# A change to a kernel

A Trainium2 kernel in raw Bass. Each change is traced through the code before it is run; then its result is given, and at the end why.

## The inputs

From the reference program:

~~~python
D_MODEL = 1024
BATCH = 1
SEQ = 256
DEPTH = 2
N_MIXERS = 2
N_MAMBA = (DEPTH + 1) // 2
N_MOBA = DEPTH // 2
SSM_EXPAND = 2
SSM_D_INNER = SSM_EXPAND * D_MODEL
SSM_HEAD_DIM = 64
SSM_HEADS = SSM_D_INNER // SSM_HEAD_DIM
SSM_GROUPS = 8
SSM_HEADS_PER_GROUP = SSM_HEADS // SSM_GROUPS
SSM_STATE = 128
SSM_CONV = 4
SSM_CHUNK = 256
SSM_CONV_DIM = SSM_D_INNER + 2 * SSM_GROUPS * SSM_STATE
SSM_IN_DIM = SSM_D_INNER + SSM_CONV_DIM + SSM_HEADS
ATTN_HEAD_DIM = 64
ATTN_HEADS = D_MODEL // ATTN_HEAD_DIM
MOBA_BLOCK = 256
MOBA_TOPK = 3
MOBA_Q_CHUNK = 16
ALIBI_MAX_BIAS = 8.0
D_FF = 2816
RMS_EPS = 1e-6
N_A_LAYERS = (DEPTH + 1) // 2
N_B_LAYERS = DEPTH // 2
Q_BLOCK = 128
SB_HEADS = 16
SB_HEAD_DIM = D_MODEL // SB_HEADS
DSA_HEADS = 16
DSA_LATENT = 128
DSA_V_DIM = D_MODEL // DSA_HEADS
IDX_HEADS = 8
IDX_DIM = 64
TOPK_MAX = 256
DSA_IN = DSA_HEADS * DSA_LATENT + DSA_LATENT + IDX_HEADS * IDX_DIM + IDX_DIM + IDX_HEADS
NUM_BUCKETS = 32
MAX_DISTANCE = 128
CONV_W = 3
def setup_inputs(seed=0):
    out = dict(first_inputs(seed))
    for name, value in second_inputs(seed + 1).items():
        if name != "x":
            out[name + "_2"] = value
    return out
def setup_inputs(seed=0):
    import zlib
    import numpy as np
    out = dict(_drawn_inputs(seed))
    spreads = {}
    factors = {'ssm_conv_b': 6.287,
     'ssm_d': 5.198,
     'ssm_norm_w': 3.286,
     'ada_b_2': 3.425,
     'norm_mix_2': 3.035,
     'norm_ffn_2': 2.69,
     'dsa_q_norm_2': 8.0,
     'dsa_k_norm_2': 8.0,
     'ffn_conv_b_2': 8.0}
    for name, (base, spread) in spreads.items():
        noise = np.random.default_rng([zlib.crc32(name.encode()), seed]).standard_normal(out[name].shape)
        drawn = base * np.exp(spread * noise) if base else spread * noise
        out[name] = __import__('jax').numpy.asarray(drawn.astype(out[name].dtype))
    for name, factor in factors.items():
        out[name] = (out[name] * factor).astype(out[name].dtype)
    return out
~~~

## The kernel

This version passes the check below. Parts that the changes do not touch are left out, as marked.

~~~python
from contextlib import ExitStack
import numpy as np
import concourse.bass as bass
from concourse import mybir
F32 = mybir.dt.float32
F32R = mybir.dt.float32r
BF16 = mybir.dt.bfloat16
ALU = mybir.AluOpType
ACT = mybir.ActivationFunctionType
AX = mybir.AxisListType
P = 128
T = 256
D = 1024
KT = D // P
DFF = 2816
HD = 64
NFB = DFF // 256
# ... lines 18 to 25 left out
RESCALED = 6
# ... lines 27 to 35 left out
STAGES = ["ffn", "mamba", "ffn", "ffn", "moba", "ffn", "sb", "cffn", "dsa", "cffn"]
NJOB = len(STAGES)
GROUP_HEADS = 4
GROUPS = {"ffn": NFB, "cffn": NFB, "mamba": 8, "moba": 4, "sb": 4, "dsa": 4}
NBLK = {"ffn": 3 * NFB, "cffn": 3 * NFB, "mamba": 32, "moba": 16, "sb": 16, "dsa": 15}
# ... lines 41 to 52 left out
PARAMS, NPARAM = offsets(PARAM_COLS)
# ... lines 54 to 57 left out
def constants():
# ... lines 59 to 74 left out
    put("fold", p % 32 == c % 32)
# ... lines 76 to 83 left out
    put("onehot", np.arange(32)[:, None] == bucket[None, :])
    return out
def score_bank(kind, i):
# ... lines 87 to 92 stand in the diff
        for q in range(16):
            out.append(("item", 16 * (job - 1) + q))
            if q == 1:
                out, held = out + held, []
        out += [("fold", (job, 0)), ("fold", (job, 1))]
        held = [("fold", (job, 2)), ("fold", (job, 3))]
# ... lines 99 to 105 left out
    for st in MODS_OF:
# ... lines 107 to 116 left out
class Plan:
    def __init__(self, stages):
# ... lines 119 to 123 left out
        for st, kind in enumerate(stages):
# ... lines 125 to 130 left out
            for st in range(len(stages)):
                self.base[name].setdefault(st, 0)
            self.base[name][len(stages)] = total[name]
# ... lines 134 to 143 stand in the diff
            out |= {"silu": g, "mul": g, "ahi": g, "alo": g}
        if kind == "cffn":
            out |= {"cid": 2 * g, "tap1": 2 * g, "tap2": 2 * g}
        if kind == "mamba":
# ... lines 148 to 151 left out
        if kind in ("moba", "sb", "dsa"):
            out |= {"sc": 4 * g, "qev": g, "lg": 4 * g, "ptp": 4 * g, "ptc": 4 * g, "pv": 2 * g,
                    "ahi": 2 * g, "alo": 2 * g}
        if kind in ("moba", "sb"):
            out |= {"kev": g, "vev": g}
        if kind in ("moba", "dsa"):
            out |= {"mx": 4 * g, "nm": 4 * g, "ex": 4 * g, "rc": 4 * g, "prs": 4 * g}
        if kind == "sb":
            out |= {"ab": 4 * g, "ea": 4 * g, "la": 4 * g, "lk": 4 * g, "prb": 4 * g, "arg": 4 * g}
        if kind == "dsa":
            out |= {"bm": g - 1, "qev2": g, "pre": 3, "wir": 1, "wic": 1, "wip": 1, "relp": 1, "wiv": 1, "relv": 1, "ix": 8, "rel": 8,
                    "isc": 10, "top": 32, "msk": 2, "ksq": 1, "kss": 1, "klr": 2, "gkq": 1, "kn": 1,
                    "ltp": 1, "ltc": 1, "qsq": 2 * g, "qss": g, "qlr": 2 * g, "ol": 2 * g, "olc": 2 * g, "wu": g}
        return out
class Steps:
    def __init__(self, eng, plan, sems):
        self.eng, self.plan, self.sems = eng, plan, sems
        self.trips = 1
    def loop(self, a, b):
        self.trips = b - a
        with self.eng.Fori(a, b) as i:
            yield i
        self.trips = 1
    def inc(self, name, ins):
        ins.then_inc(self.sems[name], 1)
        self.plan.tally[name] = self.plan.tally.get(name, 0) + self.trips
        return ins
    def wait(self, name, st, i=0, a=0, b=0):
        v = self.plan.base[name][st] + b + 1
        v = i * a + v if a else v
        if isinstance(v, int) and v <= 0:
            return
        self.eng.wait_ge(self.sems[name], v)
    def block(self, st, i=0, a=0, b=0):
        return self.plan.first[st] + b + i * a
def build(nc, weights, mods, params, consts, xin, out, stages=None):
    stages = stages or STAGES
    plan = Plan(stages)
    NST = len(stages)
    with ExitStack() as ctx:
        def sb(name, shape, dt=F32):
            return ctx.enter_context(nc.sbuf_tensor(name, shape, dt))
# ... lines 194 to 200 left out
        h_hi = sb("h_hi", [P, KT, T], F32R)
# ... lines 202 to 205 left out
        def h_lo(kk):
            return h_lo_rest[:, kk - 1, :] if kk else h_lo_first[:, :]
        work = sb("work", [P, KT * T])
        work3 = work[:, :].rearrange("p (k t) -> p k t", k=KT)
# ... lines 210 to 212 left out
        modv = sb("modv", [P, NJOB, 24])
# ... lines 214 to 220 left out
        rstd = sb("rstd", [P, T])
# ... lines 222 to 232 left out
        bank = [ctx.enter_context(nc.psum_tensor(f"bank{n}", [P, 512], F32)) for n in range(8)]
        scratch = nc.dram_tensor("scratch", (16, 384), F32, kind="Internal").ap()
        biases = nc.dram_tensor("biases", (P, 16, T), F32, kind="Internal").ap()
        def sem(name):
            return ctx.enter_context(nc.semaphore("s_" + name))
        sems = {n: sem(n) for n in list(plan.total) + ["blk", "whi", "wlo", "macc", "const", "cact", "xst", "late", "mo", "go", "gmods", "half", "half_lo", "part"]}
# ... lines 239 to 274 left out
        sqa = view(3840, 2, T)
# ... lines 276 to 287 left out
        S = work[:, 0:1536].rearrange("p (h c) -> p h c", h=4)
# ... lines 289 to 304 left out
        block = ctx.enter_context(nc.Block())
        @block.sync
        def _(eng):
            k = Steps(eng, plan, sems)
            for n in range(KT - 2):
                if n >= 4:
                    eng.wait_ge(sems["mo"], n - 3)
                eng.dma_start(first_mod[n % 4], mods[n][:, 0:2048]).then_inc(s_mo[n % 4], 16)
# ... lines 313 to 316 left out
            for n, (chunk, c) in enumerate(LATE_MODS):
                eng.wait_ge(sems["mo"], chunk - 3)
                eng.dma_start(first_mod[chunk % 4][:, c], mods[chunk][:, c]).then_inc(s_late_mod[n], 16)
# ... lines 320 to 328 left out
            def load_mod(q):
                if q < 16 * (NST - 1):
# ... lines 331 to 335 left out
                    if q in HELD and q % 4 < 2:
                        k.wait("fold", 2, b=2 + q % 4)
                    eng.dma_start(modw[q % 4], mods[KT + q // 2][:, half * 1536:(half + 1) * 1536]).then_inc(s_modw[q % 4], 16)
# ... lines 339 to 356 left out
            for m in range(KT):
                eng.wait_ge(sems["xup"], plan.base["xup"][NST - 1] + m + 1)
# ... lines 359 to 361 left out
        def _(eng):
            k = Steps(eng, plan, sems)
# ... lines 364 to 381 left out
            def gate_weights(rnd):
# ... lines 383 to 386 left out
                for n in range(4):
                    eng.dma_start(gatew[:, n, :], mods[4 * rnd + n][:, 2048:3072]).then_inc(s_gate, 16)
            def split(st, i=0, a=0, b=0):
                g = k.block(st, i, a, b + AHEAD)
                if g >= plan.nblk:
# ... lines 392 to 398 left out
                k.wait(name[0], st, i, a, b)
                return k.inc(name[1], eng.activation(out_, out_, ACT.Exp, scale=-0.5))
            def norm(st):
# ... lines 402 to 410 stand in the diff
                    if final:
                        k.inc("sq", eng.activation(sq2[:, m, :], x[:, m, :], ACT.Square, scale=par_("gfin", m, 1)))
                if st == 0:
                    first_split()
                k.wait("ss", st)
                if not final:
                    rs(rstd[:, :], bank[6][:, 0:T], 1.0 / D, eps_c, ("ln", "rstd"), st)
                else:
                    k.inc("ln", eng.activation(rstd[:, :], bank[6][:, 0:T], ACT.Ln, bias=eps_c, scale=1.0 / D))
                    k.wait("ln", st)
                    k.inc("ms2", eng.activation(rstd2, rstd[:, :], ACT.Exp, scale=-1.0))
                    k.inc("rstd", eng.activation(rstd[:, :], rstd[:, :], ACT.Exp, scale=-0.5))
                    k.wait("ms2", st, b=1)
                    rs(rstd2, rstd2, 1.0 / D, eps_c, ("ln", "rstd"), st, b=1)
                for m in range(KT):
                    k.wait("t", st, b=m)
                    k.inc("hhi", eng.activation(h_hi[:, m, :], work3[:, m, :], ACT.Identity,
                                                bias=modv[:, st, m:m + 1]))
# ... lines 429 to 431 left out
            def ffn(st):
                def gate(i, a, b):
                    split(st, i, a, b)
                    eng.wait_ge(sems["blk"], k.block(st, i, a, b) + 1)
# ... lines 436 to 442 left out
                def hi(i, a, b):
                    final = i == NFB - 1
                    if (a or b) and not final:
                        eng.wait_ge(sems["blk"], k.block(st, i, a, b) + 1)
# ... lines 447 to 460 left out
            def cffn(st):
# ... lines 462 to 472 left out
                def gate(i, a, b):
                    split(st, i, a, b)
                    eng.wait_ge(sems["blk"], k.block(st, i, a, b) + 1)
                    taps(i, 0)
                def up(i, a, b):
# ... lines 478 to 480 left out
                    eng.wait_ge(sems["blk"], k.block(st, i, a, b) + 1)
                    taps(i, 1)
                def hi(i, a, b):
                    final = i == NFB - 1
                    if (a or b) and not final:
                        eng.wait_ge(sems["blk"], k.block(st, i, a, b) + 1)
# ... lines 487 to 499 left out
            def done(st, i, a, b):
                eng.wait_ge(sems["blk"], k.block(st, i, a, b) + 1)
            def mamba(st):
# ... lines 503 to 573 left out
            def heads(st, kind):
# ... lines 575 to 601 left out
                def pt(i, h):
                    if h % 2 == 0:
                        k.wait("pv", st, i, 2, -2 + h // 2 - 1)
                    if kind == "sb":
                        k.wait("arg", st, i, 4, h - 4)
# ... lines 607 to 630 left out
                def body(i, a, b, more):
# ... lines 632 to 636 left out
                    if kind == "dsa":
                        k.wait("qev", st, i, 1, 0)
# ... lines 639 to 644 left out
                    if kind == "dsa":
                        evac("qev2", Q[:, 2:4, :], bank[5])
                        k.wait("qev2", st, i, 1, 0)
# ... lines 648 to 660 left out
                        k.wait("qss", st, i, 1, 0)
# ... lines 662 to 709 left out
            def sparse_front(st):
                two = dict(a=2)
# ... lines 712 to 750 left out
        def _(eng):
            k = Steps(eng, plan, sems)
# ... lines 753 to 767 left out
            def late_split(st, part):
                g, c = plan.first[st] + 1, (slice(0, 1536), slice(1536, 2048))[part]
                eng.wait_ge(sems["whi"], g + 1)
                eng.tensor_tensor(w_lo[g % NW][:, c], raw[g % NRAW][:, c], w_hi[g % NW][:, c],
                                  ALU.subtract).then_inc(sems[("part", "wlo")[part]], 1)
            def first_split(part):
                c = (slice(0, 1024), slice(1024, 2048))[part]
                eng.wait_ge(sems[("half", "whi")[part]], 1)
                eng.tensor_tensor(w_lo[0][:, c], raw[0][:, c], w_hi[0][:, c],
                                  ALU.subtract).then_inc(sems[("half_lo", "wlo")[part]], 1)
            def fold(j, n):
# ... lines 779 to 785 left out
                else:
                    k.wait("fold", j, b=n - 2)
                    k.inc("fold", eng.tensor_reduce(folded[j % 3][:, f],
                                                    flat.rearrange("p (b c) -> p b c", c=32), AX.X, ALU.add))
# ... lines 790 to 799 left out
            def item(q):
                m, c = macc[:, 1536 * (q % 2):1536 * (q % 2 + 1)], cact[:, KT + q // 2:KT + q // 2 + 1]
                eng.wait_ge(s_modw[q % 4], 16 * (q // 4) + 16)
                if q % 16 < 2:
                    if q < 2:
                        k.wait("mods", 0)
                    else:
                        k.wait("fold", q // 16, b=q % 2)
# ... lines 808 to 822 left out
            def first_gate_fold(n):
# ... lines 824 to 826 left out
                else:
                    eng.tensor_reduce(gfold, gtr.rearrange("p (b c) -> p b c", c=32), AX.X,
                                      ALU.add).then_inc(sems["go"], 1)
# ... lines 830 to 836 left out
            def modulation(st):
                k.wait("mods", st)
                mv = modv[:, st, :]
                if st:
                    ins = tiles(st, 0, 24, 0)
                else:
                    eng.wait_ge(s_head, 16)
                    ins = eng.tensor_tensor(mv[:, 0:16], bank[7][:, 0:16], par_("modb", 0, 16), ALU.add)
                ins.then_inc(sems["xst"], 1)
                eng.wait_ge(sems["xst"], 2 * st + 1)
                if st and stages[st] == "ffn":
                    eng.tensor_scalar(mv[:, 16:24], mv[:, 16:24], 0.5, None, ALU.mult)
                eng.tensor_scalar(gs[:, st, :], mv[:, 8:16], 1.0, None, ALU.add).then_inc(sems["xst"], 1)
                eng.wait_ge(sems["xst"], 2 * st + 2)
                k.inc("modv", eng.tensor_tensor(gs[:, st, :], gs[:, st, :], par_("g", 8 * st, 8), ALU.mult))
            def norm(st):
                final = st == RESCALED
                r = rstd[:, :]
                if not final:
                    k.wait("rstd", st)
                else:
# ... lines 858 to 860 left out
                    k.wait("rstd", st, b=1)
# ... lines 862 to 865 left out
                k.wait("modv", st)
# ... lines 867 to 872 left out
                for m in range(KT):
                    k.wait("hhi", st, b=m)
                    k.inc("hlo", eng.scalar_tensor_tensor(
                        out=h_lo(m), in0=work3[:, m, :], scalar=modv[:, st, m:m + 1],
                        in1=h_hi[:, m, :], op0=ALU.add, op1=ALU.subtract))
                if st:
                    late_split(st, 1)
                if final:
                    for m in range(KT):
                        k.inc("xfin", eng.scalar_tensor_tensor(
                            out=x[:, m, :], in0=x[:, m, :], scalar=par_("gfin", m, 1), in1=rstd[:, :],
# ... lines 884 to 886 left out
            def residual(st):
                if st == 0:
# ... lines 889 to 891 left out
                    eng.tensor_scalar(modv[:, 0, 16:24], modv[:, 0, 16:24], 0.5, None,
                                      ALU.mult).then_inc(sems["go"], 1)
                    eng.wait_ge(sems["go"], KT + 4)
                token = stages[st] == "mamba"
# ... lines 896 to 919 stand in the diff
                        half = bank[two[0] // 2][:, :].rearrange("p (a t) -> p a t", a=2)
                        k.inc("xr", eng.tensor_tensor(work3[:, two[0]:two[0] + 2, :], half,
                                                      r2.unsqueeze(1).to_broadcast([P, 2, T]), ALU.mult))
                        k.wait("xr", st, b=two[0] // 2)
                    for m in two:
# ... lines 925 to 931 stand in the diff
            def ffn(st):
                def gate(i, a, b):
                    split(st, i, a, b)
                def up(i, a, b):
                    split(st, i, a, b)
                    eng.wait_ge(sems["blk"], k.block(st, i, a, b) + 1)
# ... lines 938 to 941 left out
                def lo(i):
                    final = i == NFB - 1
                    k.wait("ahi", st, i, 1, 0)
# ... lines 945 to 950 stand in the diff
                up(0, 0, 1)
                lo(0)
                for n in range(1, NFB):
# ... lines 954 to 961 left out
            def cffn(st):
# ... lines 963 to 965 left out
                def taps(i, up):
                    b, dst = bank[5 if up else 4], cu if up else cg
                    k.wait("cid", st, i, 2, up)
                    for tap, name in ((1, "tap1"), (0, "tap2")):
# ... lines 970 to 972 left out
                        for m in range(2):
                            ins = eng.scalar_tensor_tensor(
                                out=dst[:, m, lag:T], in0=b[:, m * T:(m + 1) * T - lag],
                                scalar=cw(i, 22 * up + m, tap), in1=dst[:, m, lag:T], op0=ALU.mult, op1=ALU.add)
# ... lines 977 to 987 left out
                def lo(i):
                    final = i == NFB - 1
                    k.wait("ahi", st, i, 1, 0)
# ... lines 991 to 997 stand in the diff
                        split(st, i, a, b)
                        lo(i)
                gate(0, 0, 0)
                up(0, 0, 1)
                lo(0)
                for n in range(1, NFB):
# ... lines 1004 to 1009 left out
            def mamba(st):
                two = dict(a=2)
                k.inc("sq0", eng.memset(sqa, 0.0))
# ... lines 1013 to 1042 left out
                def cum():
# ... lines 1044 to 1049 left out
                    lo = slice(32, 64)
# ... lines 1051 to 1089 left out
                def lo(i):
# ... lines 1091 to 1150 left out
            def heads(st, kind):
# ... lines 1152 to 1195 left out
                def arg(i, h):
                    if kind == "sb":
                        k.wait("ptp", st, i, 4, h - 4)
                        k.inc("arg", eng.tensor_tensor(S[:, h, :], S[:, h, :], bank[7 - h % 2][:, 0:384], ALU.subtract))
# ... lines 1200 to 1204 left out
                def mask_bias(i):
# ... lines 1206 to 1208 left out
                    for c0, c1, bb in ((0, 128, 128), (128, 384, 0)):
                        ins = eng.tensor_tensor(masked[:, :, c0:c1], bias[:, :, bb:bb + c1 - c0],
                                                maskb[:, c0:c1].unsqueeze(1).to_broadcast([P, 4, c1 - c0]), ALU.add)
# ... lines 1212 to 1221 stand in the diff
                        if more:
                            out_lo(i, 0)
                            out_lo(i, 1)
                            if i < n - 1:
                                split(st, i, a, b + 2)
                    else:
                        split(st, i, a, b + 2)
                        if more:
                            out_lo(i, 0)
                            arg(i, 2)
                            arg(i, 3)
                            out_lo(i, 1)
                    softmax(i, 0)
                    for h in range(4):
# ... lines 1236 to 1239 left out
                        if h == 3 and kind == "sb" and i == n - 1:
                            arg(n, 0)
                        finish(i, h)
                    if kind == "moba" and more:
# ... lines 1244 to 1265 left out
            def sparse_front(st):
# ... lines 1267 to 1305 left out
                k.inc("msk", eng.tensor_tensor(maskb, isc, con_("causal"), ALU.add))
            programs = {"ffn": ffn, "cffn": cffn, "mamba": mamba, "moba": lambda st: heads(st, "moba"),
                        "sb": lambda st: heads(st, "sb"), "dsa": lambda st: heads(st, "dsa")}
            eng.wait_ge(sems["cact"], 1)
            for n in range(KT - 2):
# ... lines 1311 to 1313 left out
                else:
                    eng.wait_ge(sems["mo"], n)
                    ins = eng.scalar_tensor_tensor(out=macc[:, 0:2048], in0=first_mod[n % 4], scalar=cact[:, n:n + 1],
                                                   in1=macc[:, 0:2048], op0=ALU.mult, op1=ALU.add)
                ins.then_inc(sems["mo"], 1)
            for n, (chunk, cols) in enumerate(LATE_MODS):
                eng.wait_ge(s_late_mod[n], 16)
                eng.wait_ge(sems["mo"], KT - 2 + n)
                for c in (slice(512, 1024), slice(0, 512)) if n == 3 else (cols,):
                    eng.scalar_tensor_tensor(out=macc[:, c], in0=first_mod[chunk % 4][:, c],
                                             scalar=cact[:, chunk:chunk + 1], in1=macc[:, c],
                                             op0=ALU.mult, op1=ALU.add).then_inc(sems["mo"], 1)
            first_split(0)
            modulation(0)
# ... lines 1328 to 1336 stand in the diff
            def begin(st, i, a, b):
                if st == 0 and isinstance(i, int) and i == 0 and b == 0:
                    eng.wait_ge(sems["half_lo"], 1)
                elif st == 0 and isinstance(i, int) and i == 0 and b == 1:
                    eng.wait_ge(sems["whi"], k.block(0, b=1) + 1)
                elif st and isinstance(i, int) and i == 0 and b == 1:
                    eng.wait_ge(sems["part"], st)
                else:
                    eng.wait_ge(sems["wlo"], k.block(st, i, a, b) + 1)
                s = k.block(st, 0 if a % NW == 0 else i, a, b) % NW
# ... lines 1347 to 1351 left out
            def gemm(dst, st, i=0, a=0, b=0, tokens=False, first=False, between=None):
                hi, lo = [w.rearrange("p (k n) -> p k n", k=KT) for w in begin(st, i, a, b)]
                both = [(m, slice(m * P, (m + 1) * P), dst[:, m * T:(m + 1) * T]) for m in range(2)]
                if first:
                    for kk in range(KT):
                        k.wait("hhi", st, b=kk)
                        for m, part, d in both:
                            eng.matmul(d, hi[:, kk, part], h_hi[:, kk, :], start=kk == m == 0, stop=False,
# ... lines 1360 to 1363 left out
                    for kk in range(0 if st else KT):
                        if kk == 4:
                            eng.wait_ge(sems["wlo"], 1)
                        for m, part, d in both:
                            eng.matmul(d, lo[:, kk, part], h_hi[:, kk, :], start=False, stop=False,
                                       skip_group_check=True)
                    for kk in range(KT):
                        k.wait("hlo", st, b=kk)
                        for m, part, d in both:
                            mm = eng.matmul(d, hi[:, kk, part], h_lo(kk), start=False, stop=kk == KT - 1,
                                            skip_group_check=True)
                elif st == 0 and isinstance(i, int) and i == 0 and b == 1:
                    for kk in range(KT):
                        for m, part, d in both:
                            eng.matmul(d, hi[:, kk, part], h_lo(kk), start=kk == m == 0, stop=False,
                                       skip_group_check=True)
                            eng.matmul(d, hi[:, kk, part], h_hi[:, kk, :], start=False, stop=False,
                                       skip_group_check=True)
                    eng.wait_ge(sems["wlo"], k.block(0, b=1) + 1)
                    for kk in range(KT):
                        for m, part, d in both:
                            mm = eng.matmul(d, lo[:, kk, part], h_hi[:, kk, :], start=False, stop=kk == KT - 1,
                                            skip_group_check=True)
                else:
                    for m, part, d in both:
                        if m and between:
                            between()
# ... lines 1391 to 1397 stand in the diff
                                eng.matmul(d, hi[:, kk, part], h_lo(kk), start=True, stop=False)
                                eng.matmul(d, hi[:, kk, part], h_hi[:, kk, :], start=False, stop=False)
                                eng.matmul(d, lo[:, kk, part], h_hi[:, kk, :], start=False, stop=False)
                            else:
                                mm = three(d, hi[:, kk, part], lo[:, kk, part], h_hi[:, kk, :], h_lo(kk),
                                           kk == 0, kk == KT - 1)
                mm.then_inc(sems["blk"], 1)
            def gemm_out(st, i=0, a=0, b=0, ready=None, fresh=False):
                hi, lo = [w.rearrange("p (k n) -> p k n", k=2) for w in begin(st, i, a, b)]
                for kk in range(2):
                    ready(kk)
                    for m in range(KT):
                        part = slice(m * P, (m + 1) * P)
                        mm = three(acc(m), hi[:, kk, part], lo[:, kk, part], a_hi[:, kk, :], a_lo[:, kk, :],
                                   fresh and kk == m % 2 == 0, False, True)
                mm.then_inc(sems["blk"], 1)
            def first_modulation():
# ... lines 1415 to 1418 left out
                k.inc("mods", mm)
            def modulation(st):
                k.wait("fold", st, b=3)
                k.wait("modv", st - 1)
                k.inc("mods", eng.matmul(bank[7][:, 0:96], con_("fold"), folded[st % 3][:, 0:96], start=True, stop=True))
            def squares(st, pair):
                final = st == RESCALED
                for m in (2 * pair, 2 * pair + 1):
                    for r in range(2 if final else 1):
                        k.wait("sq", st, b=(2 * m + r) if final else m)
                        mm = eng.matmul(bank[6][:, r * T:(r + 1) * T], con_("ones"), (sq2 if r else work3)[:, m, :],
                                        start=m == r == 0, stop=m == KT - 1, skip_group_check=True)
                if pair == 3:
# ... lines 1432 to 1438 stand in the diff
                            m, b = what
                            k.wait("sqa", st, b=2 * b + r if kinds == 2 else b)
                        else:
                            m = what
                            k.wait("sq", st, b=2 * m + r if kinds == 2 else m)
                        mm = eng.matmul(bank[6][:, r * T:(r + 1) * T], con_("ones"), (sq2 if r else work3)[:, m, :],
                                        start=n == r == 0, stop=n == len(order) - 1, skip_group_check=True)
                k.inc("ss", mm)
            def fill(st):
                hi = begin(st, 0, 0, 0)[0].rearrange("p (k n) -> p k n", k=KT)
                for n in range(FILL.get(st, 14)):
                    eng.matmul(bank[5][:, 0:T], hi[:, n % KT, 0:P], hi[:, n % KT, :], start=True, stop=True)
            def norm(st):
                if st == 0:
                    for pair in range(4):
                        squares(0, pair)
                    for m in range(2):
                        eng.matmul(bank[5][:, 0:T], con_("ones"), work3[:, m, :], start=True, stop=True)
                    first_modulation()
            def ffn(st):
                kind = stages[st]
                free4, per4, free5, per5 = ("silu", 1, "mul", 1) if kind == "ffn" else ("tap2", 2, "tap2", 2)
# ... lines 1461 to 1475 left out
                for i in k.loop(2, NFB - 1):
                    gate(i, 3, -1)
                    up(i, 3, 0)
                    down(i, 3, 1)
# ... lines 1480 to 1485 stand in the diff
                hi, lo = [w.rearrange("p (k n) -> p k n", k=2) for w in begin(st, 0, 0, NBLK[stages[st]] - 1)]
                k.wait("alo", st, b=2 * GROUPS[stages[st]] - 2)
                for m in range(m0, m1):
                    part = slice(m * P, (m + 1) * P)
                    three(acc(m), hi[:, 0, part], lo[:, 0, part], a_hi[:, 0, :], a_lo[:, 0, :], False, False, True)
            def last(st, ready, early=0, token_squares=None):
                hi, lo = [w.rearrange("p (k n) -> p k n", k=2) for w in begin(st, 0, 0, NBLK[stages[st]] - 1)]
                ffn = stages[st] in ("ffn", "cffn")
                ahi, alo = (z_hi, z_lo) if ffn else (a_hi, a_lo)
                more = st + 1 < NST
                if st == 0:
                    eng.wait_ge(sems["const"], 1)
                    eng.wait_ge(sems["late"], 2)
# ... lines 1499 to 1519 stand in the diff
                    elif m == 7:
                        mm.then_inc(sems["blk"], 1)
                if more and not token:
                    summed_squares(st + 1)
                elif more:
# ... lines 1525 to 1529 left out
            def mamba(st):
                def timestep():
                    k.wait("rstd", st)
                    for kk in range(KT):
                        ws = slice(40 * kk, 40 * kk + 32)
                        mm = three(bank[6][0:32, 0:T], ws_hi[:, ws], ws_lo[:, ws], h_hi[:, kk, :], h_lo(kk),
# ... lines 1536 to 1612 left out
                n = GROUPS["mamba"]
# ... lines 1614 to 1618 left out
                def token_squares():
                    k.wait("yac", st, b=n - 1)
                    eng.matmul(bank[6][:, 0:T], ones, sqa[:, 0, :], start=True, stop=False)
                    k.inc("rs2p", eng.matmul(bank[6][:, 0:T], ones, sqa[:, 1, :], start=False, stop=True))
                k.wait("dec", st, b=4 * n - 1)
# ... lines 1624 to 1640 stand in the diff
                    elif kind == "sb":
# ... lines 1642 to 1651 stand in the diff
                        r, m = slice(HD * (h % 2), HD * (h % 2) + HD), h // 2
                        if kind == "moba":
                            eng.matmul(b[:, 0:P], Q[r, m, 0:P], KB[r, m, 0:P], start=True, stop=True)
                            mm = eng.matmul(b[:, P:384], Q[r, m, P:T], KB[r, m, :], start=True, stop=True)
                        elif kind == "sb":
                            eng.matmul(b[:, 0:T], KB[r, m, 0:P], Q[r, m, :], start=True, stop=True)
                            mm = eng.matmul(b[:, T:384], KB[r, m, P:T], Q[r, m, P:T], start=True, stop=True)
                        else:
                            if h == 3:
                                k.wait("qlr", st, i, 2, 1)
                            if i == 0:
                                k.wait("kn", st)
                            eng.matmul(b[:, 0:P], Q[:, h, 0:P], kn[:, 0:P], start=True, stop=False,
                                       skip_group_check=True)
                            mm = eng.matmul(b[:, P:384], Q[:, h, P:T], kn, start=False, stop=i > 0,
                                            skip_group_check=True)
                            if i == 0:
                                k.wait("msk", st, b=1)
                                mm = eng.matmul(b[:, 0:384], ident_b, maskb, start=False, stop=True,
                                                skip_group_check=True)
                        k.inc("sc", mm)
# ... lines 1673 to 1721 left out
                def body(i, a, b, more):
# ... lines 1723 to 1731 left out
                    if more:
                        k.wait("qev", st, i, 1, 0)
                        values(i, 0)
                        turn(i, 2)
                        turn(i, 3)
                    if kind == "dsa":
                        if more:
# ... lines 1739 to 1754 stand in the diff
                if kind == "dsa":
                    sparse_front(st)
                    body(0, 0, 3, False)
# ... lines 1758 to 1785 left out
                last(st, lambda: k.wait("alo", st, b=2 * n - 1), early=7 if kind == "dsa" else 4)
            def sparse_front(st):
                def index_scores(heads):
                    k.wait("pre", st, b=1 if heads[0] < 4 else 2)
# ... lines 1790 to 1796 left out
                k.wait("modv", st)
# ... lines 1798 to 1802 left out
                o, _ = PARAMS["relb"]
# ... lines 1804 to 1833 left out
def pack(inp):
# ... lines 1835 to 1849 left out
    def ffn(i, j):
# ... lines 1851 to 1856 left out
    def mamba():
# ... lines 1858 to 1878 left out
    mods = np.concatenate([f["mod_w"].reshape(6, D, 3 * D),
                           f["ada_w_2"].reshape(2, D, 2, 3 * D).transpose(0, 2, 1, 3).reshape(4, D, 3 * D)])
    mods = mods.reshape(NJOB * KT, P, 3 * D)
# ... lines 1882 to 1897 left out
    order = [t for g in range(8) for t in (2 * g, 2 * g + 1, 16 + g, 24 + g)]
# ... lines 1899 to 1921 left out
~~~

## The check

Each version is built for the chip and then run in the instruction-level simulator with its race detector on. The run must end, and the outputs must be finite and agree with the reference within bounds. A version can fail by a data race, a semaphore race, a deadlock, NaN or inf, wrong values, a read of memory that it has not written, or a refusal by the build. The simulator fills memory that was never written with NaN and refuses most reads of bytes that still belong to an earlier tile. The race detector takes semaphore waits and drains, with what follows from them, as order. Queue order serves between TensorE's matmuls and transposes, except in the row-tile case below; on another engine it does not order a compute instruction's write after an earlier compute instruction's read, whatever the distance. It also counts as data races, when nothing orders them, two engines on one PSUM bank and 32-partition quadrant, reads included; two matmuls from different row tiles of one tiling mode into one bank and quadrant; and two Pool instructions in which different Q7 cores both read or both write the same 16 partitions, the cores being counted from each operand's start partition. A wait on an engine's compute instruction covers its earlier compute instructions. Most reads of SBUF or PSUM bytes last written under another tensor's name are refused, padding included.

## Change 1, to the kernel above

~~~diff
--- before.py
+++ after.py
@@ -87,6 +87,12 @@
     if kind == "dsa":
         return 4, 6, 5, 7
     return (5, 6, 7, 4) if i else (4, 5, 6, 7)
+def out_order(st):
+    if st + 1 >= len(STAGES) or STAGES[st] == "mamba" or st + 1 == RESCALED:
+        return tuple(range(KT))
+    return 6, 0, 1, 2, 3, 4, 5, 7
+def six_first(st):
+    return out_order(st)[0] == 6
 def side_list(st):
     out, held = [], []
     for job in MODS_OF.get(st, ()):
@@ -134,10 +140,10 @@
         self.total = total
     def steps(self, st, kind):
         g = GROUPS[kind]
-        out = {"fold": 4 if st else 0, "mods": 1, "modv": 1, "pair": 3, "xup": 8, "sq": 8, "ss": 1, "ln": 1, "rstd": 1,
+        out = {"fold": 4 if st else 0, "mods": 1, "modv": 1, "pair": 4 if six_first(st) else 3, "xup": 8, "sq": 8, "ss": 1, "ln": 1, "rstd": 1,
                "t": 8, "hhi": 8, "hlo": 8, "ahi": 0, "alo": 0}
         if st and self.stages[st - 1] != "mamba":
-            out |= {"sqa": 4 if st == RESCALED else 3}
+            out |= {"sqa": 4 if st == RESCALED else 5}
         if st == RESCALED:
             out |= {"sq": 16, "ln": 2, "rstd": 2, "ms2": 4, "xfin": 8}
         if kind in ("ffn", "cffn"):
@@ -402,9 +408,9 @@
                 if st == 0 or stages[st - 1] in ("ffn", "cffn"):
                     eng.preload_act_table_set(EXP_LN)
                 final = st == RESCALED
-                for m in range(KT):
+                for n, m in enumerate(out_order(st - 1) if st else range(KT)):
                     if st:
-                        k.wait("xup", st - 1, b=m)
+                        k.wait("xup", st - 1, b=n)
                     elif m == 0:
                         eng.wait_ge(s_in, 16)
                     k.inc("sq", eng.activation(work3[:, m, :], x[:, m, :], ACT.Square))
@@ -896,24 +902,18 @@
                 if token:
                     k.wait("rs2", st, b=1)
                 nxt = st + 1
-                summed = nxt < NST and not token
                 final = nxt == RESCALED
                 def add_squares(m, other):
-                    for r in range(2 if final else 1):
-                        if other - m == 1:
-                            k.wait("sq", nxt, b=2 * other + r if final else other)
-                        else:
-                            k.wait("sqa", nxt, b=1)
+                    for r in range(2):
+                        k.wait("sq", nxt, b=2 * other + r)
                         s = sq2 if r else work3
                         k.inc("sqa", eng.tensor_tensor(s[:, m, :], s[:, m, :], s[:, other, :], ALU.add))
-                for two in ((0, 1), (2, 3), (4, 5), (6, 7)):
-                    if summed and two[0] == (6 if final else 4):
+                turns = ((6,), (0, 1), (2, 3), (4, 5), (7,)) if six_first(st) else ((0, 1), (2, 3), (4, 5), (6, 7))
+                for n, two in enumerate(turns):
+                    if final and two[0] == 6:
                         add_squares(0, 1)
-                    if summed and two[0] == 6 and not final:
-                        add_squares(2, 3)
-                        add_squares(0, 2)
-                    if two[0] < 6:
-                        k.wait("pair", st, b=two[0] // 2)
+                    if two[-1] < 7:
+                        k.wait("pair", st, b=n)
                     else:
                         eng.wait_ge(sems["blk"], plan.first[st] + NBLK[stages[st]])
                     if token:
@@ -925,7 +925,7 @@
                         k.inc("xup", eng.scalar_tensor_tensor(
                             out=x[:, m, :], in0=work3[:, m, :] if token else acc(m),
                             scalar=modv[:, st, 16 + m:17 + m], in1=x[:, m, :], op0=ALU.mult, op1=ALU.add))
-                if summed and final:
+                if final:
                     add_squares(2, 3)
                 if nxt < NST:
                     late_split(nxt, 0)
@@ -945,6 +945,8 @@
                     k.inc("alo", eng.tensor_tensor(z_lo if final else a_lo[:, :, :], act,
                                                    z_hi if final else a_hi[:, :, :], ALU.subtract))
                 def down(i, a, b):
+                    if i == NFB - 1 and 0 < st < NST - 1:
+                        modulation(st + 1)
                     split(st, i, a, b)
                     lo(i)
                 gate(0, 0, 0)
@@ -991,7 +993,8 @@
                     k.inc("alo", eng.tensor_tensor(z_lo if final else a_lo[:, :, :], act,
                                                    z_hi if final else a_hi[:, :, :], ALU.subtract))
                 def down(i, a, b):
-                    if i == NFB - 1:
+                    if i == NFB - 1 and 0 < st < NST - 1:
+                        modulation(st + 1)
                         lo(i)
                         split(st, i, a, b)
                     else:
@@ -1212,10 +1215,13 @@
                     k.inc("bm", ins)
                 def body(i, a, b, more):
                     split(st, i, a, b)
+                    if kind == "sb" and i == 1:
+                        arg(i, 0)
+                        arg(i, 1)
                     split(st, i, a, b + 1)
                     if kind == "dsa" and more:
                         mask_bias(i)
-                    if more:
+                    if kind == "sb" and i > 1:
                         arg(i, 0)
                         arg(i, 1)
                     if kind == "dsa":
@@ -1328,9 +1334,27 @@
             for st, kind in enumerate(stages):
                 norm(st)
                 programs[kind](st)
-                if st + 1 < NST and kind != "dsa":
+                if st == 0 or kind in ("mamba", "moba", "sb"):
                     modulation(st + 1)
                 residual(st)
+        @block.gpsimd
+        def _(eng):
+            k = Steps(eng, plan, sems)
+            def add(st, m, other):
+                k.inc("sqa", eng.tensor_tensor(work3[:, m, :], work3[:, m, :], work3[:, other, :], ALU.add))
+            for st in range(1, NST):
+                if six_first(st - 1):
+                    k.wait("sq", st, b=1)
+                    add(st, 0, 6)
+                    k.wait("sq", st, b=3)
+                    add(st, 1, 2)
+                    k.wait("sqa", st, b=1)
+                    add(st, 0, 1)
+                    k.wait("sqa", st, b=2)
+                    k.wait("sq", st, b=4)
+                    add(st, 0, 3)
+                    k.wait("sq", st, b=6)
+                    add(st, 4, 5)
         @block.tensor
         def _(eng):
             k = Steps(eng, plan, sems)
@@ -1391,7 +1415,11 @@
                         for kk in range(KT):
                             if m == 0 and kk == 6 and st and isinstance(i, int) and i == 0 and b == 1:
                                 eng.wait_ge(sems["wlo"], k.block(st, b=1) + 1)
-                            if tokens:
+                            if tokens and kk == 0:
+                                eng.matmul(d, h_lo(kk)[:, part], hi[:, kk, :], start=True, stop=False)
+                                eng.matmul(d, h_hi[:, kk, part], hi[:, kk, :], start=False, stop=False)
+                                eng.matmul(d, h_hi[:, kk, part], lo[:, kk, :], start=False, stop=False)
+                            elif tokens:
                                 mm = three(d, h_hi[:, kk, part], h_lo(kk)[:, part], hi[:, kk, :], lo[:, kk, :],
                                            kk == 0, kk == KT - 1)
                             elif kk == 0:
@@ -1432,7 +1460,7 @@
                     k.inc("ss", mm)
             def summed_squares(st):
                 kinds = 2 if st == RESCALED else 1
-                order = [(0, 0), (2, 1), 4, 5, 6, 7] if kinds == 2 else [4, 5, (0, 2), 6, 7]
+                order = [(0, 0), (2, 1), 4, 5, 6, 7] if kinds == 2 else [(0, 3), (4, 4), 7]
                 for n, what in enumerate(order):
                     for r in range(kinds):
                         if isinstance(what, tuple):
@@ -1480,6 +1508,8 @@
                 n = NFB - 1
                 gate(n, 3, -1)
                 up(n, 3, 0)
+                if 0 < st < NST - 1:
+                    modulation(st + 1)
                 down(n, 3, 1)
                 last(st, lambda: k.wait("alo", st, b=n))
             def early_out(st, m0, m1):
@@ -1499,21 +1529,23 @@
                     eng.wait_ge(sems["go"], KT + 2)
                     eng.matmul(bank[7][:, 96:128], con_("fold"), gfold, start=True,
                                stop=True).then_inc(sems["gmods"], 1)
-                if more and not early:
+                if more and not early and (st == 0 or not ffn):
                     modulation(st + 1)
                 if token_squares:
                     for n in range(14):
                         eng.matmul(bank[5][:, 0:T], hi[:, 0, 0:P], hi[:, 0, 0:T], start=True, stop=True)
                 ready()
                 token = stages[st] == "mamba"
-                for m in range(KT):
+                for m in out_order(st):
                     if m == 6 and more and token:
                         squares(st + 1, 0)
+                    if m == 7 and six_first(st):
+                        k.wait("xup", st, b=0)
                     part = slice(m * P, (m + 1) * P)
                     for kk in range(1 if m < early else 0, 2):
                         mm = three(acc(m), hi[:, kk, part], lo[:, kk, part], ahi[:, kk, :], alo[:, kk, :],
                                    False, False, True)
-                    if m in (1, 3, 5):
+                    if m in (1, 3, 5) or m == 6 and six_first(st):
                         k.inc("pair", mm)
                         if m == 1 and token_squares:
                             token_squares()
@@ -1624,17 +1656,18 @@
                 last(st, lambda: k.wait("alo", st, b=n - 1), token_squares=token_squares)
             def heads(st, kind):
                 n = GROUPS[kind]
-                def query_squares(i):
+                def query_squares(i, heads=(0, 1, 2, 3)):
                     k.wait("ptc", st, i, 4, -2)
-                    for h in range(4):
+                    for h in heads:
                         if h % 2 == 0:
                             k.wait("qsq", st, i, 2, h // 2)
                         for tt in range(2):
                             q2 = qsq[h // 2][:, (h % 2) * T + tt * P:(h % 2) * T + (tt + 1) * P]
                             mm = eng.matmul(bank[7][:, 2 * h + tt:2 * h + tt + 1], q2, con_("ones")[:, 0:1],
                                             start=True, stop=True)
-                    k.inc("qss", mm)
-                def scores(i):
+                    if heads[-1] == 3:
+                        k.inc("qss", mm)
+                def scores(i, heads=(0, 1, 2, 3)):
                     free = {4: ("alo", 2, -1), 5: ("vev", 1, 0), 6: ("ptc", 4, -1), 7: ("ptc", 4, -2)}
                     if i == 0 and kind != "dsa":
                         free[5], free[6] = ("kev", 1, 0), ("vev", 1, 0)
@@ -1642,10 +1675,10 @@
                         free[6], free[7] = ("arg", 4, -1), ("arg", 4, -2)
                     if kind == "dsa":
                         free[4], free[5] = ("ol", 2, -1), ("alo", 2, -1)
-                    k.wait("qev" if kind != "dsa" else "qev2", st, i, 1, 0)
+                    k.wait("qev" if kind != "dsa" or heads == (0, 1) else "qev2", st, i, 1, 0)
                     if kind != "dsa":
                         k.wait("kev", st, i, 1, 0)
-                    for h in range(4):
+                    for h in heads:
                         to = score_bank(kind, i)[h]
                         b = bank[to]
                         k.wait(free[to][0], st, i, *free[to][1:])
@@ -1739,16 +1772,21 @@
                             k.wait("qev2", st, i, 1, 0)
                             lift(i, 0)
                             values(i, 1)
-                        query_squares(i)
-                        if more:
+                            query_squares(i)
                             lift(i, 1)
+                        else:
+                            query_squares(i, (0, 1))
+                            scores(i, (0, 1))
+                            query_squares(i, (2, 3))
+                            scores(i, (2, 3))
                     else:
                         if more:
                             k.wait("kev", st, i, 1, 0)
                         gemm(bank[5 if more else 6], st, i, a, b + 2, tokens=True)
                         if more:
                             values(i, 1)
-                    scores(i)
+                    if more or kind != "dsa":
+                        scores(i)
                     if more:
                         gemm_out(st, i, a, b + (2 if kind == "dsa" else 3),
                                  lambda kk: k.wait("alo", st, i, 2, kk - 2), i == 1)
~~~

### Trace

1. The hunks in order.
 - `out_order`/`six_first`: new tile order 6,0,1,2,3,4,5,7.
 - `steps`: `pair` 4, `sqa` 5.
 - ACT `norm`: squares follow that order.
 - Vector `residual`: turns, `pair`, `xup`; sums kept only for RESCALED.
 - Vector `down` (ffn, cffn): early `modulation(st + 1)`.
 - Vector `heads`: `arg` placement for sb.
 - New gpsimd block: sums in `work3`, `sqa`.
 - Tensor `gemm` tokens: order at `kk == 0`.
 - `summed_squares`: new order list.
 - Tensor `ffn`/`last`: early modulation in bank 7, reordered tiles, `xup` wait.
 - Tensor `heads`: split `query_squares`/`scores` for dsa, banks 4 to 7.

2. Which stages are six-first? STAGES[1] is mamba, st 5 precedes RESCALED = 6, and st 9 is last. So 0, 2, 3, 4, 6, 7, 8 use the new order. The following stages 1, 3, 4, 5, 7, 8, 9 get five `sqa`. Stage 2 follows mamba and gets none; stage 6 gets four. The base arithmetic agrees with the emitters: five Pool adds, or two vector `add_squares` calls times two.

3. `pair` and `blk`. For six-first, tensor increments after m = 6, 1, 3, 5: values 1 to 4. Vector turns (6,), (0,1), (2,3), (4,5) wait `b=n`, needing 1, 2, 3, 4. Turn (7,) has `two[-1]` = 7 and waits on `blk`, incremented at m == 7, which is still last. In natural order n = 0, 1, 2 need 1, 2, 3 and (6,7) uses `blk`. Each wait names the tile it reads.

4. Does vector's read of acc(6) collide with tensor writing acc(7), which shares its bank? `if m == 7 and six_first(st): k.wait("xup", st, b=0)` waits for the first xup, tile 6. The PSUM page makes bank × quadrant the conflict unit. While tile 6 is read, tensor writes tiles 0 to 5 in other banks; after m = 1 it moves to the next bank. Can that wait deadlock? The first xup needs `pair` 1, issued earlier by tensor, and nothing after m = 7. Closed.

5. ACT squares: `sq` counts 1..8 are tiles 6,0,1,2,3,4,5,7, and `xup` `b=n` follows the same order. Pool: `sq b=1` means 6 and 0 are ready, add(0,6). `b=3` means 1 and 2 are ready, add(1,2). `sqa b=1` requires both adds, then add(0,1). `sqa b=2` plus `sq b=4` (tile 3), then add(0,3). `sq b=6` (tiles 4, 5), then add(4,5). Every read of an earlier Pool result has a completion wait. All operands start at partition 0, are float32, and lie in SBUF, so the engine is legal.

6. Tensor reads `[(0, 3), (4, 4), 7]`. `(0,3)` waits for four `sqa`: tile 0 holds 0+6+1+2+3. `(4,4)` waits for five: 4+5. Tile 7 waits `sq b=7`. All eight tiles are counted once, and start/stop fall on n = 0 and n = 2. For stage 6, `(0,0)` and `(2,1)` wait on indices 0..3, matching the vector's emission; later tiles use 2m+r.

7. Is `work3` overwritten under a Pool access? The vector's `t` writes follow `rstd`, which follows `ss`, whose matmuls waited for all five `sqa`. Is `sqa` raced by two engines? Stage 5's Pool increments precede the vector's stage 6 through ss and rstd; stage 7's Pool adds wait on its `sq`, which follows stage 6. Ordered.

8. Earlier write of work3[6]: ACT may now square tile 6 while tensor still reads `ahi`, `alo` for tiles 0 to 5 and 7. Does an activation operand occupy columns 1536 to 2047 of `work`? `S` covers 0 to 1535 only. The allocations of a_hi and z_hi are left out. The old code already wrote tiles 0 to 5 during those reads. The printed lines show no overlap.

9. Early modulation. Tensor after `up(n)` waits `fold(st+1, b=3)` and `modv(st)`, then writes bank 7; gate/up and down use other banks as far as printed. Vector at `down(NFB-1)` waits `mods`, then goes on to `split` and `lo`. Could the last fold of job st+1 sit in that final split, making a cycle? Stage 0 keeps the old place. MODS_OF and the distribution are left out; `folded[j % 3]` permits jobs to be finished ahead. Nothing printed puts the fold late. Tensor's down needing `alo` comes after its mods, so that side has no cycle.

10. Count of modulations: st 0 is late; mamba, moba and sb stay in vector's main loop; dsa stays inside its program; ffn/cffn 2, 3, 5, 7 are early. Tensor's `(st == 0 or not ffn)` leaves exactly those out of `last`. Stage 9 has none on either engine. Its final vector down now runs split, then `lo`; blocks past the end return on ACT's side, and the vector's twin is left out.

11. sb `arg`: it runs at i == 1 after the first split, and at i > 1 after the second; `more` covered i ≥ 1. The `ptp` wait is unchanged. Any tensor gemm in front needs at most block b, already split ahead when AHEAD is at least 1. Each `arg` is issued once.

12. Token `kk == 0`: products lo·hi, hi·hi, hi·lo, start on the first only. These are the three products, and `mm` is bound at kk ≥ 1. Correct.

13. dsa `more == False`: heads 0, 1 wait `qev`, which covers Q[:, 0:2], and use banks 4 and 6. Bank 5, source of `qev2`, is written only by head 2, after `qev2`. Bank 7 collects squares; `qss` increments once, at heads (2,3); head 3 waits `qlr` before overwriting bank 7. Does tensor now block on `msk` before `qss`? `msk` ends vector's sparse_front, and no printed line makes it need `qss`. `kn` is still waited before the first score.

14. Weighing: the riskiest new access is Pool's in-place sum beside ACT and tensor, closed by the `sq`/`sqa` waits; next is bank 3, closed by the xup wait. Residual risks are the unseen fold placement (deadlock) and aliasing in `work` (race). The forecast is a pass.

Verdict before the run: it passes the check (chance of passing: 75 in 100).

### Result

The version passed the check. It also gave the right result on a Trainium2 chip.

## Why change 1 passed

A near version failed with a data race:

~~~text
PsumBankConflict: PSUM bank conflict (core 0): PE WRITE(bank3) and the earlier DVE READ(bank3) both use PSUM bank 3, partitions 0-31, and nothing orders them: the earlier instruction is DVE instruction #147 and engine PE is only synchronized with DVE instructions through #135.
[cut]
~~~

From that version to this one:

~~~diff
--- before.py
+++ after.py
@@ -1540,4 +1540,6 @@
                     if m == 6 and more and token:
                         squares(st + 1, 0)
+                    if m == 7 and six_first(st):
+                        k.wait("xup", st, b=0)
                     part = slice(m * P, (m + 1) * P)
                     for kk in range(1 if m < early else 0, 2):
~~~

The most fragile place is PSUM bank 3. Tile 6 is now finished first, and vector's turn `(6,)` reads it after `pair` 1, while tile 7 is still to be written. Tiles 6 and 7 share bank 3: the token path reads them through `bank[two[0] // 2]`, and the message names bank3.

The rule is on the PSUM page: two engines may not access one bank and quadrant at once, even at different columns. In the passing version `if m == 7 and six_first(st): k.wait("xup", st, b=0)` stands before tile 7's matmuls. The first `xup` is the increment on the instruction that reads tile 6, so that read is complete.

The near version lacks only those two lines. Its message reports a PE write to bank3 against DVE instruction #147, with PE synchronized only through #135. That instruction is likely the tile 6 update.

The previous kernel took tiles 6 and 7 together after `blk`, when both were written, so it needed no such wait. The new wait cannot close a cycle: the first `xup` needs `pair` 1, which tensor issues after its first tile, and nothing from tile 7.

The Pool sums hold through the `sq` and `sqa` waits, and tensor waits for the fourth and fifth `sqa`.

The trace in hindsight. The forecast was right. Step 4 decided it: it asked whether the read of acc(6) meets the write of acc(7) and closed it with the line the near version lacks. Steps 5 and 6 recount correctly: 2, 4, 5 and 7 squares before the Pool reads them, then 4 and 5 `sqa` before the matmuls. 

Step 8 rested on unprinted allocations of `a_hi` and `z_hi`, step 9 on the unprinted fold placement, step 11 on the value of AHEAD, and step 13 on the unprinted `qev` evacuation and the vector code around `msk`. The pass settles these for the simulator: no race and no deadlock was found. The chip run gave the right result as well.

To carry over. When a change reorders output tiles so that another engine reads one before its PSUM bank neighbour is written, check that the later matmul waits for completion of that read, even though the columns differ.
